# A change to a kernel

A Trainium2 kernel in raw Bass. Each change is traced through the code before it is run; then its result is given, and at the end why.

## The inputs

From the reference program:

~~~python
D_MODEL = 1024
BATCH = 1
SEQ = 512
DEPTH = 1
CHUNK = 64
Q_BLOCK = 128
FOX_HEADS = 8
FOX_HEAD_DIM = 64
FOX_WIDTH = FOX_HEADS * FOX_HEAD_DIM
DIFF_HEADS = 4
DIFF_HALF_DIM = 64
DIFF_HEAD_DIM = 2 * DIFF_HALF_DIM
DIFF_WIDTH = DIFF_HEADS * DIFF_HEAD_DIM
MIX_WIDTH = FOX_WIDTH + DIFF_WIDTH
IN_COLS = 3 * FOX_WIDTH + FOX_HEADS + 3 * DIFF_WIDTH
PEER_HEADS = 8
PEER_N_KEYS = 128
PEER_N_EXPERTS = PEER_N_KEYS * PEER_N_KEYS
PEER_HALF_DIM = 128
PEER_QUERY_DIM = 2 * PEER_HALF_DIM
PEER_TOPK = 16
PEER_TOKEN_BLOCK = 128
RMS_EPS = 1e-6
kernel_name = "hybrid_fox_diffattn_peer_block"
_drawn_inputs = setup_inputs
def setup_inputs(seed: int = 0) -> dict:
    key = jax.random.key(seed)
    ks = jax.random.split(key, 17)
    f32 = jnp.float32
    n = lambda k, shape, sc: jax.random.normal(k, shape, f32) * sc
    return {
        "x": n(ks[0], (BATCH, SEQ, D_MODEL), 1.0),
        "norm1_g": 1.0 + n(ks[1], (DEPTH, D_MODEL), 0.02),
        "w_in": n(ks[2], (DEPTH, D_MODEL, IN_COLS), D_MODEL ** -0.5),
        "b_f": 2.5 + n(ks[3], (DEPTH, FOX_HEADS), 0.5),
        "lambda_q1": n(ks[4], (DEPTH, DIFF_HALF_DIM), 0.1),
        "lambda_k1": n(ks[5], (DEPTH, DIFF_HALF_DIM), 0.1),
        "lambda_q2": n(ks[6], (DEPTH, DIFF_HALF_DIM), 0.1),
        "lambda_k2": n(ks[7], (DEPTH, DIFF_HALF_DIM), 0.1),
        "subln_g": 1.0 + n(ks[8], (DEPTH, DIFF_HEAD_DIM), 0.02),
        "w_out": n(ks[9], (DEPTH, MIX_WIDTH, D_MODEL), MIX_WIDTH ** -0.5),
        "norm2_g": 1.0 + n(ks[10], (DEPTH, D_MODEL), 0.02),
        "peer_w_q": n(ks[11], (DEPTH, D_MODEL, PEER_HEADS * PEER_QUERY_DIM), D_MODEL ** -0.5),
        "peer_sub_keys": n(ks[12], (DEPTH, PEER_HEADS, 2, PEER_N_KEYS, PEER_HALF_DIM), PEER_HALF_DIM ** -0.5),
        "peer_u": n(ks[13], (DEPTH, PEER_N_EXPERTS, D_MODEL), D_MODEL ** -0.5),
        "peer_v": n(ks[14], (DEPTH, PEER_N_EXPERTS, D_MODEL), 0.5),
        "final_g": 1.0 + n(ks[15], (D_MODEL,), 0.02),
    }
def setup_inputs(seed=0):
    import zlib
    import numpy as np
    out = dict(_drawn_inputs(seed))
    spreads = {}
    factors = {}
    for name, (base, spread) in spreads.items():
        noise = np.random.default_rng([zlib.crc32(name.encode()), seed]).standard_normal(out[name].shape)
        drawn = base * np.exp(spread * noise) if base else spread * noise
        out[name] = __import__('jax').numpy.asarray(drawn.astype(out[name].dtype))
    for name, factor in factors.items():
        out[name] = (out[name] * factor).astype(out[name].dtype)
    return out
~~~

## The kernel

This version passes the check below. Parts that the changes do not touch are left out, as marked.

~~~python
import math
from contextlib import ExitStack
import concourse.bass as bass
from concourse import mybir
F32 = mybir.dt.float32
I32 = mybir.dt.int32
U32 = mybir.dt.uint32
ALU = mybir.AluOpType
ACT = mybir.ActivationFunctionType
AX = mybir.AxisListType.X
P = 128
HALF_BANK = 256
BANK = 512
EPS = 1e-6
BIG = 1e30
HUGE = 3e38
LAMBDA_INIT = 0.8 - 0.6 * math.exp(-0.3 * 0)
GROUPS = [[0], [1, 2, 3]]
HOSTS = 1
SHARE_ATTEND = [1.5, 2.2, 3.3, 4.4]
SHARE_ROWS = (3.6, 3.6)
SHARE_COLS = (1.0, 2.2)
EARLY_HEADS = 3
TURN_LAG, VALUES_LAG = 3, 4
COLS = 4
U_RING = 4
V_RING = 4
# ... lines 28 to 33 stand in the diff
def weight_slabs(w_in, w_out, peer_w_q, heads):
    def rows(a):
        return a.reshape(-1, P, a.shape[1]).transpose(1, 0, 2).reshape(P, -1)
    starts = [base + c for base in (0, FOX, 2 * FOX, 3 * FOX + heads, 4 * FOX + heads, 5 * FOX + heads)
              for c in range(0, FOX, HALF_BANK)]
    d = w_out.shape[0]
    return ([rows(w_in[:, c:c + HALF_BANK]) for c in starts]
            + [rows(w_out[r:r + BANK, c:c + BANK]) for r in range(0, d, BANK) for c in range(0, d, BANK)]
            + [rows(peer_w_q[:, c:c + HALF_BANK]) for c in range(0, peer_w_q.shape[1], HALF_BANK)]
            + [rows(w_in[:, 3 * FOX:3 * FOX + heads])])
def build(nc, x, x_cols, g1_cols, slabs, f_cols, b_f, lambda_q1, lambda_k1, lambda_q2, lambda_k2, subln_g,
          norm2_g, sub_cols, peer_u, peer_v, peer_uv, final_g, out):
    _, SEQ, D = x.shape
    KC = D // P
    FH = b_f.shape[1]
    HD = lambda_q1.shape[1]
    DH = subln_g.shape[1]
    NDH = D // 2 // DH
    FW = FH * HD
    TILES = SEQ // P
# ... lines 54 to 56 left out
    SLAB = HALF_BANK
# ... lines 58 to 60 left out
    max_n = P * max(len(g) for g in GROUPS)
    in_kinds = []
    for kind, base in (("qa", 0), ("ka", FW), ("va", 2 * FW),
                       ("qb", 3 * FW + FH), ("kb", 4 * FW + FH), ("vb", 5 * FW + FH)):
        for c in range(0, FW, SLAB):
            in_kinds.append((kind, base + c, c))
    N_IN, N_OUT = len(in_kinds), (D // BANK) ** 2
# ... lines 68 to 75 left out
    def run_of(g, half):
        return [(t, it) for t in GROUPS[g] for it in items_of(half)]
# ... lines 78 to 82 left out
    halves = [(t, half) for g in range(len(GROUPS)) for half in range(2) for t in GROUPS[g]]
# ... lines 84 to 88 left out
    def parts_of(g, s):
        return list(range(len(GROUPS[g]))) if in_rows(g, s) else [0, 1]
    def turned(g, s):
        return len(GROUPS[g]) == 1 and in_kinds[s][0] not in ("va", "vb")
# ... lines 93 to 102 left out
    def share(p):
        kind, tiles = p[0], len(GROUPS[p[1]]) if len(p) > 1 and p[0] != "attend" else 1
        if kind == "attend":
            _, g, half, step = p
# ... lines 107 to 111 left out
        if kind in ("project", "query"):
            by_rows = in_rows(p[1], p[2]) if kind == "project" else tiles == 1
            if kind == "query" and by_rows and p[2] % 2:
                return 1
            return SHARE_ROWS[0] if by_rows else SHARE_COLS[0] + SHARE_COLS[1] * tiles
        return {"norm1": 4, "xT": 2, "forget": 6, "mix": 4, "mixT": 1, "turn": 1, "selq": 2, "norm2": 4, "hT": 2, "lambda": 1, "lamrow": 1, "keys": 1.0 * tiles}[kind]
    def woven(a, b):
# ... lines 119 to 124 left out
        return [p for _, p in sorted(placed(a) + placed(b), key=lambda x: x[0])]
    def normed(g, t):
        return [("norm1", g, t), ("xT", g, t)]
    def pieces_of(g):
        tiles, last = GROUPS[g], GROUPS[g][-1]
        ps = normed(g, tiles[0])
        fox_in = projections(g, 0, N_IN // 2)
        values_at = fox_in.index(("project", g, 4, 0))
        ps += fox_in[:values_at] + [("forget", g)] + fox_in[values_at:values_at + 1] + [("selq", g, tiles[0])] + fox_in[values_at + 1:]
# ... lines 134 to 138 left out
        for s in range(steps_of(g, 0)):
            fox += [("attend", g, 0, s)]
            fox += [("selq", g, t + 1) for t in tiles[:-1] if s == FH * tiles.index(t) + 2]
            fox += [("mixT", g, t, 0) for t in tiles[:-1] if s == over(t, 0) + 2]
        for s in range(steps_of(g, 1)):
            dif += [("attend", g, 1, s)]
            dif += [("mix", g, t) for t in tiles if s == over(t, 1)]
            dif += [("mixT", g, last, 0)] if s == 2 else []
            dif += [("mixT", g, t, 1) for t in tiles[:-1] if s == over(t, 1) + 3]
        ps += woven(fox, projections(g, N_IN // 2, N_IN))
        if g == 0:
            ps += [("lamrow",)]
        ps += woven(dif, [("outproj", g, s, t) for s in range(N_OUT // 2) for t in tiles])
        for s in range(N_OUT // 2, N_OUT):
            for t in tiles:
                if s == N_OUT // 2 and t == last:
                    ps += [("mixT", g, t, 1)]
                ps += [("outproj", g, s, t)]
                if s == N_OUT - 1 and t == tiles[0]:
                    ps += [("norm2", g, t)]
        ps += [("hT", g, tiles[0])]
        for t in tiles[1:]:
            ps += [("norm2", g, t), ("hT", g, t)]
        queries = []
        for hd in range(PH):
            queries += [("query", g, 2 * hd)]
            if hd > (1 if g == 0 else 0):
                queries += [("keys", g, hd - 1)]
            queries += [("query", g, 2 * hd + 1)]
            if g == 0 and hd == 0:
                queries += [("keys", g, hd)]
            if g + 1 < len(GROUPS) and hd in range(PH // 2, PH // 2 + len(GROUPS[g + 1]) - 1):
                queries += normed(g + 1, GROUPS[g + 1][hd - PH // 2 + 1])
# ... lines 172 to 178 left out
    AFTER = [[] for _ in range(SLOTS * GAPS)]
# ... lines 180 to 188 left out
    slab_order, slab_last_use = [], {}
    for p in ORDER:
# ... lines 191 to 193 left out
        elif kind in ("xT", "hT"):
            MM += [(kind, p[2], hf) for hf in range(2) if p[1] > 0 or kind == "hT"]
        elif kind in ("forget", "lamrow", "query"):
# ... lines 197 to 204 left out
        elif kind == "outproj":
            MM.append(p)
            slab_used = (p[1], N_IN + p[2])
        elif kind == "keys":
            MM += [("keys", p[2], t) for t in GROUPS[p[1]]]
        if kind == "query" and (len(GROUPS[p[1]]) > 1 or p[2] < 2 or p[2] % 2 == 0):
            slab_used = (p[1], N_IN + N_OUT + p[2] // 2)
        if slab_used is not None:
            if slab_used not in slab_last_use:
                slab_order.append(slab_used)
# ... lines 215 to 217 left out
    for p in ORDER:
        if p[0] in ("norm1", "mix", "norm2") and p[:2] != ("norm1", 0):
# ... lines 220 to 222 left out
            if kind != "mix":
                reader = ("xT" if kind == "norm1" else "hT", t, 1)
# ... lines 225 to 227 left out
    ON_SCALAR = ("project", "turn", "mixT", "hT", "query", "keys")
    with ExitStack() as ctx:
        def sb(name, shape, dt=F32):
            return ctx.enter_context(nc.sbuf_tensor(name, shape, dt))
        def sem(name):
            return ctx.enter_context(nc.semaphore(name))
        h = sb("h", [P, TILES, D])
        act_mem = sb("act_mem", [P, 4 * D])
        actT = act_mem[:, 0:KC * max_n].rearrange("p (c n) -> p c n", c=KC)
        causal = act_mem[:, KC * max_n:KC * max_n + SEQ]
        dist = act_mem[:, KC * max_n + SEQ:4 * D]
        store = sb("store", [P, PH * 2 * K1 + KC * max_n + KC * SEQ])
        key_sc = store[:, 0:HEADS * 2 * K1].rearrange("p (h k) -> p h k", k=2 * K1)
        q_at = PH * 2 * K1
        k_at = q_at + KC * max_n
        assert k_at + KC * SEQ >= HEADS * 2 * K1
        qT = store[:, q_at:k_at].rearrange("p (c n) -> p c n", c=KC)
        kv_t = store[:, k_at:k_at + KC * SEQ].rearrange("p (c n) -> p c n", c=KC)
        v_all = sb("v_all", [P, TILES, D])
        qyT = sb("qyT", [P, 3, max_n])
        w_ring = sb("w_ring", [P, W_RING, KC, SLAB])
# ... lines 249 to 253 left out
        map_mem = sb("map_mem", [P, 4 * D])
        s_maps = map_mem[:, 0:S_RING * SEQ].rearrange("p (s n) -> p s n", s=S_RING)
        pT = map_mem[:, S_RING * SEQ:4 * D].rearrange("p (s n) -> p s n", s=2)
# ... lines 257 to 260 left out
        g1c = sb("g1c", [P, KC])
# ... lines 262 to 265 left out
        wf = sb("wf", [P, KC, FH])
# ... lines 267 to 270 left out
        selq = sb("selq", [P, FH // 2, 2, P])
        caug = sb("caug", [P, SEQ])
# ... lines 273 to 308 left out
        slab_mem = [m[:, k * KC * SLAB:(k + 1) * KC * SLAB]
                    for m in (w_ring[:, :, :, :].rearrange("p s c n -> p (s c n)"),
                              v_ring[:, :, :].rearrange("p a b -> p (a b)"),
                              u_ring[:, :, :].rearrange("p a b -> p (a b)")) for k in range(2)]
        assert len(slab_mem) == EARLY_PLACES
        v_flat = v_all[:, :, :].rearrange("p a b -> p (a b)")
        w_flat = w_ring[:, :, :, :].rearrange("p s c n -> p (s c n)")
        ur_flat = u_ring[:, :, :].rearrange("p a b -> p (a b)")
        vr_flat = v_ring[:, :, :].rearrange("p a b -> p (a b)")
        row_mem = [m[:, k * 2 * D:(k + 1) * 2 * D]
                   for m in (v_flat, map_mem, ur_flat, vr_flat, w_flat, act_mem) for k in range(2)]
        EARLY_ROWS, FREED_ROWS = 4, 8
        assert len(row_mem) == ROW_RING
        def bank(name):
            return ctx.enter_context(nc.psum_tensor(name, [P, BANK], F32))
        acc = [bank("acc0"), bank("acc1")]
        mm = [bank("mm0"), bank("mm1"), acc[0]]
        sc_b = [bank("sc0"), bank("sc1"), acc[1]]
        tr_b = bank("tr")
        o_b = bank("o")
        x_in = [sem(f"x_in{t}") for t in range(TILES)]
        consts_in = sem("consts_in")
# ... lines 331 to 336 stand in the diff
        rstd2_ready = sem("rstd2_ready")
        slab_in = [sem(f"slab_in{i}") for i in range(EARLY_PLACES)]
        subk_in = sem("subk_in")
        pool_const = sem("pool_const")
        dve_const = sem("dve_const")
        mm_full = sem("mm_full")
        mm_copied = sem("mm_copied")
        mm_drained = sem("mm_drained")
        xs_ready = sem("xs_ready")
        act_norm = sem("act_norm")
        dve_chain = sem("dve_chain")
        eps_ready = sem("eps_ready")
        squared = sem("squared")
        norm_ask = sem("norm_ask")
        selq_ready = sem("selq_ready")
        sc_full, sc_drained = sem("sc_full"), sem("sc_drained")
        exp_done = sem("exp_done")
        comb_done = sem("comb_done")
        tr_full, tr_drained = sem("tr_full"), sem("tr_drained")
        pv_done = sem("pv_done")
# ... lines 357 to 375 left out
        def emptied(name):
            scalar = name[0] in ON_SCALAR
            count = sum((u[0] in ON_SCALAR) == scalar for u in MM[:mm_no[name] + 1])
            return (mm_copied if scalar else mm_drained), count
# ... lines 380 to 386 left out
        def slab_view(n, sl):
            w = slab_mem[slab_place(n)[0]]
            if N_IN <= sl < N_IN + N_OUT:
                return w.rearrange("p (c n) -> p c n", n=BANK)
            return w.rearrange("p (c n) -> p c n", c=KC)
# ... lines 392 to 397 left out
        def v_row(n, c):
            return row_mem[row_place(n, c)[0]][:, D:2 * D]
        def by_row(n, c):
            return GRP * n + GRP - 2 + c - (GRP - 2) * COLS + 1
        def pieces_in(n, grp, gap):
            return AFTER[(n * GRP + grp) * GAPS + gap]
        TK = 28
        TK_IDX = 25
        TK_NEG = 26
        PARTS = 9
        FIN = 3
        assert PARTS == GAPS
        block = ctx.enter_context(nc.Block())
        @block.sync
        def _(sp):
            sp.dma_start(g1c[:, :], g1_cols).then_inc(g1_in, 16)
            sp.dma_start(xs[:, :], x_cols).then_inc(xt_in, 16)
            def load_slab(n):
                g, sl = slab_order[n]
                place, before = slab_place(n)
# ... lines 418 to 424 stand in the diff
            sp.dma_start(wf[:, :, :].rearrange("p c n -> p (c n)"), f_cols).then_inc(consts_in, 16)
            sp.dma_start(bf[:, :], b_f.rearrange("a p -> p a")).then_inc(consts_in, 16)
            for i, v in enumerate((lambda_q1, lambda_q2, lambda_k1, lambda_k2)):
                sp.dma_start(lam_in[:, i, :], v).then_inc(consts_in, 16)
            sp.dma_start(sub_c[:, :], subln_g.rearrange("a p -> p a")).then_inc(consts_in, 16)
            for n in range(EARLY_PLACES - 1, N_IN):
                load_slab(n)
            sp.dma_start(g2b[:, :], norm2_g.broadcast_to([P, D])).then_inc(gains_in, 16)
            sp.dma_start(subkT[:, :, :].rearrange("p c n -> p (c n)"), sub_cols).then_inc(subk_in, 16)
            for n in range(N_IN, N_IN + N_OUT + 2):
                load_slab(n)
            for t in range(1, TILES):
                sp.dma_start(h[:, t, :], x[0, t * P:(t + 1) * P, :]).then_inc(x_in[t], 16)
            sp.dma_start(gfb[:, :], final_g.rearrange("(a n) -> a n", a=1).broadcast_to([P, D])).then_inc(out_done, 16)
            for n in range(N_IN + N_OUT + 2, len(slab_order)):
                load_slab(n)
            for t in range(TILES - 1):
                sp.wait_ge(fin_step, FIN * t + FIN)
                sp.dma_start(out[0, t * P:(t + 1) * P, :], fin[:, :]).then_inc(out_done, 16)
            sp.wait_ge(fin_step, FIN * TILES)
            sp.dma_start(out[0, SEQ - P:SEQ, BANK:D], fin[:, BANK:D]).then_inc(out_done, 16)
            sp.wait_ge(last_scaled, 1)
            sp.dma_start(out[0, SEQ - P:SEQ, 0:BANK], fin[:, 0:BANK]).then_inc(out_done, 16)
            sp.wait_ge(out_done, 16 * (TILES + 2))
        @block.gpsimd
        def _(pool):
# ... lines 451 to 471 left out
            def gather_row(n, c):
# ... lines 473 to 478 left out
                elif place == FREED_ROWS:
                    pool.wait_ge(mm_full, len(MM))
# ... lines 481 to 498 left out
                for c in range(TOPK):
                    gather_row(n, c)
        @block.tensor
        def _(pe):
            def mm_bank(name):
                n = mm_no[name]
                if n >= len(mm):
                    pe.wait_ge(*emptied(MM[n - len(mm)]))
                return mm[n % len(mm)]
            def transposes(name, src):
                b = mm_bank(name)
                for j in range(4):
                    last = nc.tensor.transpose(b[:, j * P:(j + 1) * P], src(j), ident[:, :])
                last.then_inc(mm_full, 1)
            def slab(g, sl):
                n = slab_order.index((g, sl))
                pe.wait_ge(slab_in[slab_place(n)[0]], 16 * slab_count(n))
                return slab_view(n, sl)
            def rows_out(name, j, w):
                bk = mm_bank(name)
# ... lines 519 to 524 stand in the diff
            def cols_out(name, n, w, q):
                bk = mm_bank(name)
                for c in range(KC):
# ... lines 528 to 533 stand in the diff
                    last = nc.tensor.transpose(bk[:, q * P:(q + 1) * P], staged[:, at, q * P:(q + 1) * P], ident[:, :])
                last.then_inc(mm_full, 1)
            def piece(kind, *p):
                if kind == "xT" and p[0] > 0:
                    pe.wait_ge(xs_ready, xs_no[("norm1", p[1])])
                    for hf in range(2):
# ... lines 540 to 546 stand in the diff
                        rows_out((kind, *p), q, w)
                    else:
                        cols_out((kind, *p), P * len(GROUPS[g]), w, q)
                elif kind == "turn":
                    g, sl = p
                    pe.wait_ge(*emptied(("project", g, sl, 0)))
                    turn((kind, *p), sl % 2)
                elif kind == "forget":
                    n = P * len(GROUPS[p[0]])
                    pe.wait_ge(consts_in, 16 * 7)
                    bk = mm_bank((kind, *p))
                    if p[0] == 0:
                        for c in range(KC):
                            last = nc.tensor.matmul(bk[:, 0:FH], actT[:, c, 0:P], wf[:, c, :], start=(c == 0), stop=(c == KC - 1))
                        last.then_inc(mm_full, 1)
                        pe.wait_ge(*emptied(("forget", 0)))
                        nc.tensor.transpose(mm_bank(("fturn", 0))[0:FH, 0:P], f_rows[:, :], ident[:, :]).then_inc(mm_full, 1)
                        return
                    for c in range(KC):
                        last = nc.tensor.matmul(bk[0:FH, 0:n], wf[:, c, :], actT[:, c, 0:n], start=(c == 0), stop=(c == KC - 1))
                    last.then_inc(mm_full, 1)
                elif kind == "lamrow":
                    pe.wait_ge(dve_const, 1)
                    nc.tensor.matmul(mm_bank(("lamrow",))[:, 0:1], ones_row[:, :], lam_s[0:1, 4:5],
                                     start=True, stop=True).then_inc(mm_full, 1)
                elif kind == "attend":
                    attend(*p)
                elif kind == "mixT":
                    g, t, hf = p
                    if hf == 0:
                        pe.wait_ge(o_drained, half_no[(t, 0)] + 1)
                    else:
                        pe.wait_ge(xs_ready, xs_no[("mix", t)])
                    transposes(("mixT", t, hf), lambda j: mix[:, (4 * hf + j) * P:(4 * hf + j + 1) * P])
                elif kind == "outproj":
                    g, sl, t = p
                    w = slab(g, N_IN + sl)
                    hf = sl * 2 // N_OUT
                    pe.wait_ge(*emptied(("mixT", t, hf)))
                    bk, j = mm_bank((kind, *p)), GROUPS[g].index(t)
                    for c in range(KC // 2):
                        last = nc.tensor.matmul(bk[:, :], qT[:, KC // 2 * hf + c, j * P:(j + 1) * P], w[:, c, :],
                                                start=(c == 0), stop=(c == KC // 2 - 1))
                    last.then_inc(mm_full, 1)
                elif kind == "hT":
                    for hf in range(2):
                        if p[0] == 0 and hf == 0:
                            pe.wait_ge(first_half, 1)
                        else:
                            pe.wait_ge(xs_ready, xs_no[("norm2", p[1])])
# ... lines 597 to 604 stand in the diff
                    else:
                        pe.wait_ge(*emptied(("query", g, c2 - 1)))
# ... lines 607 to 617 stand in the diff
                        last.then_inc(mm_full, 1)
            def attend(g, half, step):
                if step == 0:
                    pe.wait_ge(*emptied(("project", g, N_IN // 2 * (half + 1) - 1, len(GROUPS[g]) - 1)))
                if half == 0:
                    scores(g, half, step)
                    turned_map(g, half, step)
                else:
                    turned_map(g, half, step)
                    scores(g, half, step)
                values(g, half, step)
            def scores(g, half, step):
                if at_step(g, half, step):
                    t, it = at_step(g, half, step)
                    nk, j = P * (t + 1), GROUPS[g].index(t)
                    if it == 0:
                        pe.wait_ge(selq_ready, 2 * (t + 1))
                    for m in maps_of(it):
                        k = map_no[(t, m)]
                        if k >= len(sc_b):
# ... lines 638 to 641 left out
                        else:
                            lo, ch = HD * ((m - FH) % 2), KC // 2 + (m - FH) // 2
                        mo = nc.tensor.matmul(bk[:, 0:nk], qT[lo:lo + HD, ch, j * P:(j + 1) * P], kv_t[lo:lo + HD, ch, 0:nk],
                                              start=True, stop=(m >= FH))
                        if m < FH:
                            mo = nc.tensor.matmul(bk[:, 0:nk], selq[lo:lo + 40, m // 2, t % 2, :], caug[lo:lo + 40, 0:nk], start=False, stop=True)
                        mo.then_inc(sc_full, 1)
            def turned_map(g, half, step):
                if at_step(g, half, step - TURN_LAG):
# ... lines 651 to 659 left out
                    for q in range(t + 1):
                        last = nc.tensor.transpose(tr_b[:, q * P:(q + 1) * P], s_maps[:, slot, q * P:(q + 1) * P], ident[:, :])
                    last.then_inc(tr_full, 1)
            def values(g, half, step):
                if at_step(g, half, step - VALUES_LAG):
# ... lines 665 to 670 left out
                    col = HD * it if it < FH else DH * (it - FH)
                    vcol = col if it < FH else FW + col
                    for q in range(t + 1):
                        last = nc.tensor.matmul(o_b[:, col:col + w], pT[:, k % 2, q * P:(q + 1) * P], v_all[:, q, vcol:vcol + w],
                                                start=(q == 0), stop=(q == t))
                    last.then_inc(pv_done, 1)
            def peer_group(n, g0):
                for c in range(g0, g0 + COLS):
                    first = n % PH == 0 and c == 0
                    if first:
                        pe.wait_ge(acc_drained, 2 * (n // PH))
                    if first and n // PH == TILES - 1:
                        first = False
                        for half in range(2):
                            nc.tensor.matmul(acc[half][:, :], ident[:, :], h[:, TILES - 1, half * BANK:(half + 1) * BANK],
                                             start=True, stop=False)
                    place, lap = row_place(n, c)
                    pe.wait_ge(row_in[place], 16 * lap)
                    pe.wait_ge(diag_done, TOPK * n + c + 1 - HOSTED)
                    for half in range(2):
# ... lines 691 to 696 stand in the diff
            for tile in range(HOSTS):
                for n in range(PH * tile, PH * tile + PH):
                    for grp in range(GRP):
                        for gap in range(GAPS):
                            for p_ in pieces_in(n, grp, gap):
                                piece(*p_)
            for n in range(PH * HOSTS, HEADS):
                for grp in range(GRP):
                    peer_group(n, grp * COLS)
        @block.scalar
        def _(act):
            asked = [0]
            given = [0]
            def mm_wait(name):
                act.wait_ge(mm_full, mm_done(name))
                return mm[mm_no[name] % len(mm)]
            def four(b):
                return b[:, :].rearrange("p (c n) -> p c n", c=4)
            def root(dst, src, scale, count=None):
                asked[0] += 1
# ... lines 717 to 719 left out
            def norm_rows(kind, t, st):
                if xs_prev.get((kind, t)) is not None:
                    act.wait_ge(mm_full, mm_done(xs_prev[(kind, t)]))
# ... lines 723 to 730 left out
            def query_scale(knd, ch):
                return HD ** -0.5 if knd == "qa" else -(HD ** -0.5) / slopes[ch - KC // 2]
            def piece(kind, *p):
# ... lines 734 to 736 left out
                elif kind == "norm2":
                    if p[0] > 0:
                        act.wait_ge(*emptied(("outproj", p[0], N_OUT - 1, p[1])))
# ... lines 740 to 742 left out
                elif kind == "project":
                    g, sl, q = p
                    n = P * len(GROUPS[g])
                    knd, _, col = in_kinds[sl]
# ... lines 747 to 750 left out
                    if turned(g, sl):
                        nc.scalar.activation(staged[:, sl % 2, :], bk[:, 0:SLAB], ACT.Copy, scale=own).then_inc(mm_copied, 1)
                    elif knd in ("va", "vb"):
                        col += FW if knd == "vb" else 0
                        nc.scalar.activation(v_all[:, GROUPS[g][q], col:col + SLAB], bk[:, 0:SLAB], ACT.Copy, scale=own).then_inc(mm_copied, 1)
                    else:
                        ch = col // P + q + (KC // 2 if knd in ("qb", "kb") else 0)
                        if knd in ("ka", "kb"):
                            t0 = GROUPS[g][0] * P
# ... lines 760 to 762 left out
                elif kind == "turn":
                    g, sl = p
                    knd, _, col = in_kinds[sl]
                    bk = mm_wait((kind, *p))
                    for q in range(2):
                        ch = col // P + q + (KC // 2 if knd in ("qb", "kb") else 0)
                        if knd in ("ka", "kb"):
                            last = nc.scalar.activation(kv_t[:, ch, 0:P], bk[:, q * P:(q + 1) * P], ACT.Copy)
                        else:
                            last = nc.scalar.activation(qT[:, ch, 0:P], bk[:, q * P:(q + 1) * P], ACT.Copy, scale=query_scale(knd, ch))
                    last.then_inc(mm_copied, 1)
                elif kind == "mixT":
                    g, t, hf = p
                    j = GROUPS[g].index(t)
                    bk = mm_wait(("mixT", t, hf))
                    if hf == 0:
# ... lines 779 to 782 left out
                elif kind == "hT":
                    g, t = p
                    j = GROUPS[g].index(t)
                    for hf in range(2):
                        bk = mm_wait(("hT", t, hf))
                        nc.scalar.activation(actT[:, 4 * hf:4 * hf + 4, j * P:(j + 1) * P], four(bk), ACT.Copy).then_inc(mm_copied, 1)
                    if g == 0:
                        act.wait_ge(*emptied(("outproj", g, N_OUT - 1, t)))
                        norm_rows("norm2", t, 4)
                elif kind == "query":
                    g, c2 = p
                    n = P * len(GROUPS[g])
                    bk = mm_wait((kind, *p))
                    if len(GROUPS[g]) > 1 or c2 < 2:
                        nc.scalar.activation(qyT[:, c2 % 3, 0:n], bk[:, 0:n], ACT.Copy).then_inc(mm_copied, 1)
                    elif c2 % 2 == 0:
                        nc.scalar.activation(staged[:, c2 // 2 % 2, :], bk[:, 0:SLAB], ACT.Copy).then_inc(mm_copied, 1)
                    else:
                        for q in range(2):
                            last = nc.scalar.activation(qyT[:, (c2 - 1 + q) % 3, 0:n], bk[:, q * P:(q + 1) * P], ACT.Copy)
                        last.then_inc(mm_copied, 1)
                elif kind == "keys":
                    g, hd = p
                    for t in GROUPS[g]:
                        bk = mm_wait(("keys", hd, t))
                        if g == 0:
                            act.wait_ge(rstd2_ready, 1)
                        nc.scalar.activation(key_sc[:, PH * t + hd, :], bk[:, 0:2 * K1], ACT.Copy,
# ... lines 811 to 816 left out
                elif kind == "forget":
                    n = P * len(GROUPS[p[0]])
# ... lines 819 to 907 left out
        def _(dve):
# ... lines 909 to 911 left out
            def link(ins):
                chain[0] += 1
                ins.then_inc(dve_chain, 1)
                dve.wait_ge(dve_chain, chain[0])
# ... lines 916 to 919 left out
            def mm_wait(name):
                dve.wait_ge(mm_full, mm_done(name))
# ... lines 922 to 929 left out
            def piece(kind, *p):
                if kind == "norm1":
# ... lines 932 to 937 left out
                    link(nc.vector.reciprocal(stat[:, 2:3], stat[:, 1:2]))
                    nc.vector.tensor_scalar(xs[:, :], h[:, t, :], stat[:, 2:3], None, ALU.mult).then_inc(xs_ready, 1)
                elif kind == "xT":
                    g, t = p
                    j = GROUPS[g].index(t)
                    if j == 0 and g > 0:
                        dve.wait_ge(mm_full, mm_done(("query", g - 1, 2 * PH - 1)))
                    for hf in range(2 if g else 0):
                        bk = mm_wait(("xT", t, hf))
                        nc.vector.tensor_tensor(out=actT[:, 4 * hf:4 * hf + 4, j * P:(j + 1) * P], in0=four(bk),
                                                in1=g1c[:, 4 * hf:4 * hf + 4].unsqueeze(2).broadcast_to([P, 4, P]),
                                                op=ALU.mult).then_inc(mm_drained, 1)
                elif kind == "forget":
                    g, = p
                    n, t0 = P * len(GROUPS[g]), P * GROUPS[g][0]
# ... lines 953 to 959 left out
                    dve.wait_ge(*emptied(("forget", g) if g else ("fturn", 0)))
                    from_act(nc.vector.scalar_tensor_tensor(out=e_f[:, 0:n], in0=z_f[:, 0:n], scalar=-1.0, in1=z_f[:, 0:n],
                                                            op0=ALU.mult, op1=ALU.max), 2)
                    link(nc.vector.scalar_tensor_tensor(out=z_f[:, 0:n], in0=z_f[:, 0:n], scalar=0.0, in1=e_f[:, 0:n],
                                                        op0=ALU.min, op1=ALU.subtract))
                    init = 0.0 if t0 == 0 else c_all[:, t0 - 1:t0]
                    link(nc.vector.tensor_tensor_scan(c_all[:, t0:t0 + n], ones[0:FH, :].broadcast_to([FH, n]), z_f[:, 0:n],
                                                      init, ALU.mult, ALU.add))
                    for lo in (0, HD):
                        link(nc.vector.tensor_scalar(caug[lo:lo + FH, t0:t0 + n], c_all[:, t0:t0 + n], -1.0, None, ALU.mult))
                elif kind == "selq":
# ... lines 971 to 973 left out
                    for odd in range(2):
                        own = HD * odd + 32
                        nc.vector.tensor_tensor(out=selq[own:own + FH, :, t % 2, :],
# ... lines 977 to 979 left out
                elif kind == "lambda":
                    link(nc.vector.tensor_tensor(out=lam_in[:, 0:2, :], in0=lam_in[:, 0:2, :], in1=lam_in[:, 2:4, :], op=ALU.mult))
                    from_act(nc.vector.tensor_reduce(lam_s[0:1, 0:2], lam_in[:, 0:2, :], AX, ALU.add))
                    link(nc.vector.tensor_tensor(out=lam_s[0:1, 5:6], in0=lam_s[0:1, 3:4], in1=lam_s[0:1, 2:3], op=ALU.subtract))
                    link(nc.vector.tensor_scalar(sub_c[:, :], sub_c[:, :], 1.0 - LAMBDA_INIT, None, ALU.mult))
                    nc.vector.tensor_scalar(lam_s[0:1, 4:5], lam_s[0:1, 5:6], LAMBDA_INIT, None, ALU.subtract).then_inc(dve_const, 1)
                elif kind == "lamrow":
                    bk = mm_wait(("lamrow",))
                    nc.vector.tensor_copy(neglam[:, :], bk[:, 0:1]).then_inc(mm_drained, 1)
                    dve.wait_ge(*emptied(("lamrow",)))
                elif kind == "attend":
                    attend(*p)
                elif kind == "mix":
                    g, t = p
                    dve.wait_ge(pv_done, item_no[(t, ITEMS - 1)] + 1)
                    if t > 0:
                        dve.wait_ge(mm_full, mm_done(("mixT", t - 1, 1)))
                    link(nc.vector.reciprocal(rinv[t % 2][:, FH:MAPS], rowsum[t % 2][:, FH:MAPS]))
                    firsts = rinv[t % 2][:, FH:MAPS].rearrange("p (a b) -> p a b", b=2)[:, :, 0:1]
                    nc.vector.tensor_tensor(out=mix[:, FW:D].rearrange("p (a n) -> p a n", a=NDH),
                                            in0=o_b[:, :].rearrange("p (a n) -> p a n", a=NDH),
                                            in1=firsts.broadcast_to([P, NDH, DH]), op=ALU.mult).then_inc(o_drained, 1)
                    dve.wait_ge(o_drained, half_no[(t, 1)] + 1)
                    if xs_prev[("mix", t)] is not None:
                        dve.wait_ge(mm_full, mm_done(xs_prev[("mix", t)]))
                    link(nc.vector.tensor_tensor(out=xs[:, 0:FW], in0=mix[:, FW:D], in1=mix[:, FW:D], op=ALU.mult))
                    from_act(nc.vector.tensor_reduce(stat[:, 8:8 + NDH], xs[:, 0:FW].rearrange("p (a n) -> p a n", a=NDH),
                                                     AX, ALU.add))
                    link(nc.vector.reciprocal(rinv[t % 2][:, 0:NDH], stat[:, 12:12 + NDH]))
# ... lines 1009 to 1011 left out
                elif kind == "outproj":
                    g, sl, t = p
                    bk = mm_wait((kind, *p))
                    if sl >= N_OUT // 2:
                        dve.wait_ge(*emptied(("outproj", g, sl - N_OUT // 2, t)))
                    hs = h[:, t, sl % 2 * BANK:(sl % 2 + 1) * BANK]
                    nc.vector.tensor_tensor(out=hs, in0=bk[:, :], in1=hs, op=ALU.add).then_inc(mm_drained, 1)
                    if g == 0 and sl >= N_OUT - 2:
                        if sl == N_OUT - 2:
                            dve.wait_ge(gains_in, 16)
                        dve.wait_ge(*emptied((kind, *p)))
                        lo = sl % 2 * BANK
                        nc.vector.tensor_tensor(out=xs[:, lo:lo + BANK], in0=h[:, t, lo:lo + BANK], in1=g2b[:, lo:lo + BANK],
                                                op=ALU.mult).then_inc(first_half if sl == N_OUT - 2 else xs_ready, 1)
                elif kind == "norm2":
                    g, t = p
                    dve.wait_ge(*emptied(("outproj", g, N_OUT - 1, t)))
# ... lines 1029 to 1033 left out
                    link(nc.vector.reciprocal(rstd2[:, t:t + 1], stat[:, 5:6]))
                    nc.vector.scalar_tensor_tensor(out=xs[:, :], in0=h[:, t, :], scalar=rstd2[:, t:t + 1], in1=g2b[:, :],
                                                   op0=ALU.mult, op1=ALU.mult).then_inc(xs_ready, 1)
            def attend(g, half, step):
# ... lines 1038 to 1050 left out
                if half == 1 and at_step(g, half, step - 1):
# ... lines 1052 to 1055 left out
                    link(nc.vector.reciprocal(inv[:, m2:m2 + 1], sums[:, m2:m2 + 1]))
                    link(nc.vector.scalar_tensor_tensor(out=inv[:, m1:m1 + 1], in0=sums[:, m1:m1 + 1], scalar=neglam[:, 0:1],
# ... lines 1058 to 1062 left out
                if half == 0 and at_step(g, half, step - VALUES_LAG):
                    t, it = at_step(g, half, step - VALUES_LAG)
                    if it == FH - 1:
                        dve.wait_ge(pv_done, item_no[(t, FH - 1)] + 1)
                        link(nc.vector.reciprocal(rinv[t % 2][:, 0:FH], rowsum[t % 2][:, 0:FH]))
                        if t > 0:
                            dve.wait_ge(mm_full, mm_done(("mixT", t - 1, 0)))
                        nc.vector.tensor_tensor(out=mix[:, 0:FW].rearrange("p (a n) -> p a n", a=FH),
                                                in0=o_b[:, :].rearrange("p (a n) -> p a n", a=FH),
# ... lines 1072 to 1075 left out
            def topk_first(n, par):
                dve.wait_ge(*emptied(("keys", n % PH, n // PH)))
# ... lines 1078 to 1143 left out
            def topk_gates(n, par):
                def after(k):
                    after_topk(n, k)
                dve.wait_ge(gexp_done, n + 1)
                nc.vector.reciprocal(gsum[:, :], gsum[:, :]).then_inc(topk_step, 1)
                after(27)
                nc.vector.tensor_scalar(gate[:, par, :], gexp[:, :], gsum[:, 0:1], None, ALU.mult).then_inc(topk_step, 1)
                after(28)
# ... lines 1152 to 1201 left out
                nc.vector.tensor_tensor(out=stat[:, 10:11], in0=stat[:, 8:9], in1=stat[:, 9:10], op=ALU.add).then_inc(fin_step, 1)
                dve.wait_ge(fin_root, t + 1)
                nc.vector.reciprocal(fin_inv[:, :], stat[:, 7:8]).then_inc(fin_step, 1)
                dve.wait_ge(fin_step, FIN * t + 2)
                dve.wait_ge(last_made, 2)
                nc.vector.tensor_scalar(fin[:, BANK:D], fin[:, BANK:D], fin_inv[:, 0:1], None, ALU.mult).then_inc(fin_step, 1)
            def fin_tile(t):
                dve.wait_ge(v_used, PH * TOPK * (t + 1))
                dve.nop(nofuse=True)
                dve.wait_ge(out_done, 16 * (t + 1))
                dve.nop(nofuse=True)
                for half in range(2):
                    cols = slice(half * BANK, (half + 1) * BANK)
                    ht = h[:, t, cols] if isinstance(t, int) else h[:, bass.ds(t, 1), cols].rearrange("p a n -> p (a n)")
                    nc.vector.tensor_tensor(out=fin[:, cols], in0=acc[half][:, :], in1=ht, op=ALU.add).then_inc(acc_drained, 1)
                dve.wait_ge(acc_drained, 2 * t + 2)
                nc.vector.tensor_tensor_reduce(out=xs[:, :], in0=fin[:, :], in1=fin[:, :], scale=1.0, scalar=0.0,
                                               op0=ALU.mult, op1=ALU.add, accum_out=stat[:, 6:7]).then_inc(fin_step, 1)
                dve.wait_ge(fin_root, t + 1)
                nc.vector.reciprocal(fin_inv[:, :], stat[:, 7:8]).then_inc(fin_step, 1)
# ... lines 1222 to 1232 stand in the diff
                nc.vector.tensor_tensor(out=actT[:, 4 * hf:4 * hf + 4, 0:P],
                                        in0=xs[:, hf * BANK:(hf + 1) * BANK].rearrange("p (c n) -> p c n", c=4),
                                        in1=g1c[:, 4 * hf:4 * hf + 4].unsqueeze(2).broadcast_to([P, 4, P]),
                                        op=ALU.mult).then_inc(xt_ready, 1)
            dve.wait_ge(pool_const, 6)
            for lo in (0, HD):
                nc.vector.memset(caug[lo + 32:lo + 40, :], 1.0)
                nc.vector.tensor_copy(selq[lo:lo + FH, :, :, :],
                                      half_of(lo // HD).unsqueeze(2).unsqueeze(3).broadcast_to([FH, FH // 2, 2, P]))
            nc.vector.tensor_copy(iota_f[:, :], iota_i[:, :])
            link(nc.vector.tensor_copy(dist[:, :], fin[:, 0:SEQ].bitcast(I32)))
            link(nc.vector.scalar_tensor_tensor(out=dist[:, :], in0=dist[:, :], scalar=-1.0, in1=dist[:, :], op0=ALU.mult, op1=ALU.max))
            link(nc.vector.tensor_scalar(dist[0:CHUNK, SEQ - CHUNK:SEQ], dist[0:CHUNK, SEQ - CHUNK:SEQ], BIG, None, ALU.add))
            for p_ in BEFORE:
                piece(*p_)
            def topk_all(n, par):
# ... lines 1249 to 1257 stand in the diff
                        topk_second(n + 1, 1 - par, part)
                elif grp == 3:
                    topk_gates(n + 1, 1 - par)
            hn_tile(0)
            topk_all(0, 0)
            for tile in range(HOSTS):
                if tile:
                    hn_tile(tile)
                for n in range(PH * tile, PH * tile + PH):
                    par = n % 2
                    for grp in range(GRP):
                        k = GRP * n + grp
                        behind = ((k - 1) // GRP, (k - 1) // GRP % 2, (k - 1) % GRP * COLS)
                        for gap in range(GAPS):
                            c = gap // 2
                            if grp == 1:
                                topk_second(n + 1, 1 - par, gap)
                            elif gap == GAPS - 1:
                                next_head(n, par, grp)
                            if gap % 2 == 0 and gap < GAPS - 1:
# ... lines 1278 to 1289 left out
                dve.wait_ge(*emptied(MM[-1]))
                dve.wait_ge(*emptied(next(u for u in reversed(MM) if u[0] not in ON_SCALAR)))
                for half in range(2):
                    link(nc.vector.memset(acc[half][:, :], 0.0))
            for n in range(PH * HOSTS, HEADS):
# ... lines 1295 to 1297 left out
                for grp in range(GRP):
# ... lines 1299 to 1310 left out
                    elif grp == 3:
                        if n + 1 < HEADS:
                            topk_gates(n + 1, 1 - par)
# ... lines 1314 to 1317 left out
_INS = ['x', 'x_cols', 'g1_cols', 'slabs', 'f_cols', 'b_f', 'lambda_q1', 'lambda_k1', 'lambda_q2', 'lambda_k2', 'subln_g',
        'norm2_g', 'sub_cols', 'peer_u', 'peer_v', 'peer_uv', 'final_g']
def kernel(**inputs):
# ... lines 1321 to 1327 left out
    given['slabs'] = _np.stack(packed[:-1])
# ... lines 1329 to 1343 left out
~~~

## The check

Each version is built for the chip and then run in the instruction-level simulator with its race detector on. The run must end, and the outputs must be finite and agree with the reference within bounds. A version can fail by a data race, a semaphore race, a deadlock, NaN or inf, wrong values, a read of memory that it has not written, or a refusal by the build. The simulator fills memory that was never written with NaN and refuses most reads of bytes that still belong to an earlier tile.

## Change 1, to the kernel above

~~~diff
--- before.py
+++ after.py
@@ -28,6 +28,7 @@
 W_RING = 2
 EARLY_PLACES = 6
 EARLY_SLABS = 16
+WARM_UPS = 12
 S_RING = 6
 ROW_RING = 12
 FOX = 512
@@ -331,6 +332,8 @@
         g1_in = sem("g1_in")
         xt_in = sem("xt_in")
         xt_ready = sem("xt_ready")
+        first_slab = sem("first_slab")
+        zeros_ready = sem("zeros_ready")
         rstd_ready = sem("rstd_ready")
         gains_in = sem("gains_in")
         first_half = sem("first_half")
@@ -418,7 +421,9 @@
                 if before >= 0:
                     sp.wait_ge(mm_full, slab_last_use[slab_order[before]] + 1)
                 sp.dma_start(slab_mem[place], slabs[sl]).then_inc(slab_in[place], 16)
-            load_slab(0)
+            mid = KC * SLAB // 2
+            sp.dma_start(slab_mem[0][:, 0:mid], slabs[slab_order[0][1]][:, 0:mid]).then_inc(first_slab, 16)
+            sp.dma_start(slab_mem[0][:, mid:2 * mid], slabs[slab_order[0][1]][:, mid:2 * mid]).then_inc(slab_in[0], 16)
             sp.dma_start(h[:, 0, :], x[0, 0:P, :]).then_inc(x_in[0], 16)
             for n in range(1, EARLY_PLACES - 1):
                 load_slab(n)
@@ -519,6 +524,10 @@
                 for c in range(KC):
                     if name[1:3] == (0, 0) and c % 4 == 0:
                         pe.wait_ge(xt_ready, c // 4 + 1)
+                        if c:
+                            pe.wait_ge(slab_in[0], 16)
+                        else:
+                            pe.wait_ge(first_slab, 16)
                     last = nc.tensor.matmul(bk[:, 0:SLAB], actT[:, c, j * P:(j + 1) * P], w[:, c, :],
                                             start=(c == 0), stop=(c == KC - 1))
                 last.then_inc(mm_full, 1)
@@ -528,6 +537,17 @@
                     last = nc.tensor.matmul(bk[:, 0:n], w[:, c, q * P:(q + 1) * P], actT[:, c, 0:n],
                                             start=(c == 0), stop=(c == KC - 1))
                 last.then_inc(mm_full, 1)
+            def first_query():
+                w = slab(0, N_IN + N_OUT)
+                bks = [mm_bank(("query", 0, c2)) for c2 in range(2)]
+                for hf in range(2):
+                    pe.wait_ge(*emptied(("hT", 0, hf)))
+                    for c2 in range(2):
+                        for c in range(4 * hf, 4 * hf + 4):
+                            last = nc.tensor.matmul(bks[c2][:, 0:P], w[:, c, c2 * P:(c2 + 1) * P], actT[:, c, 0:P],
+                                                    start=(c == 0), stop=(c == KC - 1))
+                        if hf:
+                            last.then_inc(mm_full, 1)
             def turn(name, at):
                 bk = mm_bank(name)
                 for q in range(2):
@@ -540,7 +560,7 @@
                         transposes(("xT", p[1], hf), lambda j: xs[:, (4 * hf + j) * P:(4 * hf + j + 1) * P])
                 elif kind == "project":
                     g, sl, q = p
-                    w = slab(g, sl)
+                    w = slab(g, sl) if (g, sl) != slab_order[0] else slab_view(0, sl)
                     if g > 0:
                         pe.wait_ge(*emptied(("xT", GROUPS[g][0], 1)))
                     if in_rows(g, sl):
@@ -597,8 +617,12 @@
                         transposes(("hT", p[1], hf), lambda j: xs[:, (4 * hf + j) * P:(4 * hf + j + 1) * P])
                 elif kind == "query":
                     g, c2 = p
+                    if g == 0 and c2 < 2:
+                        if c2 == 0:
+                            first_query()
+                        return
                     pe.wait_ge(*emptied(("hT", GROUPS[g][-1], 1)))
-                    if len(GROUPS[g]) > 1 or c2 < 2:
+                    if len(GROUPS[g]) > 1:
                         cols_out((kind, *p), P * len(GROUPS[g]), slab(g, N_IN + N_OUT + c2 // 2), c2 % 2)
                     elif c2 % 2 == 0:
                         rows_out((kind, *p), 0, slab(g, N_IN + N_OUT + c2 // 2))
@@ -607,11 +631,14 @@
                         turn((kind, *p), c2 // 2 % 2)
                 elif kind == "keys":
                     g, hd = p
-                    pe.wait_ge(*emptied(("query", g, 2 * hd + 1)))
+                    if (g, hd) != (0, 0):
+                        pe.wait_ge(*emptied(("query", g, 2 * hd + 1)))
                     pe.wait_ge(subk_in, 16)
                     for j, t in enumerate(GROUPS[g]):
                         bk = mm_bank(("keys", hd, t))
                         for sd in range(2):
+                            if (g, hd) == (0, 0):
+                                pe.wait_ge(*emptied(("query", 0, sd)))
                             c2 = 2 * hd + sd
                             last = nc.tensor.matmul(bk[:, sd * K1:(sd + 1) * K1], qyT[:, c2 % 3, j * P:(j + 1) * P], subkT[:, c2, :],
                                                     start=True, stop=True)
@@ -691,6 +718,9 @@
                         last = nc.tensor.matmul(acc[half][:, :], diag[:, c % COLS, :], v_row(n, c)[:, half * BANK:(half + 1) * BANK],
                                                 start=first, stop=(n % PH == PH - 1 and c == TOPK - 1))
                     last.then_inc(v_used, 1)
+            pe.wait_ge(zeros_ready, 1)
+            for _ in range(WARM_UPS):
+                nc.tensor.matmul(o_b[:, 0:P], caug[:, 0:P], caug[:, 0:P], start=True, stop=True)
             pe.wait_ge(pool_const, 6)
             for p_ in BEFORE:
                 piece(*p_)
@@ -1222,11 +1252,12 @@
                 dve.wait_ge(fin_step, FIN * t + 2)
                 nc.vector.scalar_tensor_tensor(out=fin[:, :], in0=fin[:, :], scalar=fin_inv[:, 0:1], in1=gfb[:, :],
                                                op0=ALU.mult, op1=ALU.mult).then_inc(fin_step, 1)
+            nc.vector.memset(caug[:, :], 0.0).then_inc(zeros_ready, 1)
             nc.vector.memset(ones[:, :], 1.0)
             nc.vector.memset(ones_row[:, :], 1.0)
             nc.vector.memset(eps[:, :], EPS).then_inc(eps_ready, 1)
-            nc.vector.memset(selq[:, :, :, :], 0.0)
-            link(nc.vector.memset(caug[:, :], 0.0))
+            link(nc.vector.memset(selq[:, :, :, :], 0.0))
+            dve.wait_ge(zeros_ready, 1)
             dve.wait_ge(g1_in, 16)
             dve.wait_ge(xt_in, 16)
             for hf in range(2):
@@ -1249,9 +1280,10 @@
                 topk_first(n, par)
                 for part in range(PARTS):
                     topk_second(n, par, part)
-                topk_gates(n, par)
             def next_head(n, par, grp):
                 if grp == 0:
+                    if n == 0:
+                        topk_gates(n, par)
                     topk_first(n + 1, 1 - par)
                 elif grp == 1:
                     for part in range(PARTS):
~~~

### Trace

1. The hunks in order.
- A constant `WARM_UPS = 12`.
- Two semaphores, `first_slab` and `zeros_ready`.
- Slab 0 arrives as two DMAs split at `mid`; the halves raise `first_slab` and `slab_in[0]`.
- `rows_out` gains waits at c = 0 and c = 4 for the names whose `name[1:3]` is (0, 0).
- `first_query` is new: queries (0,0) and (0,1) accumulate together in two `mm` banks.
- `project` takes slab 0 by `slab_view` without the slab wait.
- `query` of group 0, c2 < 2, is routed to `first_query`.
- `keys` (0,0) waits per sub-key.
- PE gains 12 matmuls reading `caug[:, 0:P]` and writing `o_b[:, 0:P]`.
- On DVE the `caug` memset moves first and raises `zeros_ready`; the `selq` memset becomes the linked one.
- `topk_gates(0, 0)` moves from `topk_all` to `next_head` at grp 0.

2. Slab split. KC = 1024/128 = 8 and SLAB = 256, so `mid` = 1024, which holds chunks c = 0..3 in the `(c n)` layout; the second half holds c = 4..7. At c = 0 PE waits `xt_ready` 1 and `first_slab` 16; at c = 4 it waits `xt_ready` 2 and `slab_in[0]` 16. Does the later count on place 0 still hold? `slab_in[0]` gains 16 on the first lap as before, and a reload waits for `slab_last_use[...] + 1` in `mm_full`, which the last of the eight matmuls raises after both halves have been waited for. No reuse can meet the first lap's wait early.

3. Does `rows_out` see (0, 0) under some other name? A query by rows in group 0 has even c2 >= 2, giving (0, 2) and up. Only `("project", 0, 0, 0)` matches, and group 0 has a single tile, so its q-type slab is made by rows. The skipped `slab()` wait is replaced exactly there.

4. `first_query`. MM order around it is hT hf0, hT hf1, query 0, query 1, keys 0: in the printed `queries` list nothing stands between the two queries when hd = 0. With three banks, query 1 takes the bank three units back, which is hT hf0's, and `mm_bank` waits for that to be emptied; query 0 waits for the unit before hT hf0. The two accumulations lie in different banks, so one group's `start` at c = 0 cannot clear the other's bits: the Trainium skill's PSUM page puts a clear at one bank by the written quadrants. Each unit raises `mm_full` once, at hf = 1, in the order c2 = 0, then 1, matching MM. Could these waits close a cycle? They need only ACT's hT copies, which need `mm_full` from transposes already issued. No cycle appears.

5. `keys` (0,0): `emptied(("query", 0, sd))` precedes each read of `qyT[:, sd, ...]`, which ACT wrote for that c2. For sd = 1 the wait is the old one. Covered.

6. `topk_gates`. Before head 0's first group nothing has been gated: at k = 0 the group behind would be number -1. `next_head(0, 0, 0)` runs at the last gap of grp 0, calling gates for head 0 before `topk_first(1, 1)`, so step numbers 27 and 28 of head 0 still precede head 1's. Lines 1278 to 1289, where the group behind is weighed, are left out; the printed order gives no early read.

7. DVE start. `caug` memset, `ones`, `ones_row`, `eps`, then the linked `selq`; after that `zeros_ready` >= 1 orders the `caug` memset itself before the later writes on DVE. Partition starts 32 and 96 for the ones rows are unchanged.

8. Warm-ups, output side. fp32 operands from SBUF, a [128, 128] output in PSUM, K = 128: legal. `o_b` is next written by `values`, also on PE, with `start=(q == 0)`; the skill's TensorE page has matmuls start and complete in program order. DVE reads `o_b` only after `pv_done`. The junk zeros reach nobody.

9. Warm-ups, input side. `pe.wait_ge(zeros_ready, 1)` orders the memset before the reads. Who next writes those bytes? DVE: `nc.vector.memset(caug[lo + 32:lo + 40, :], 1.0)` for lo = 0 and 64, so partitions 32..39 and 96..103, every column, including columns 0..127 that all twelve matmuls read as both operands. What holds that memset behind the matmuls? DVE's waits between are `dve_chain` (its own), `zeros_ready` (its own), `g1_in` and `xt_in` (the first two DMAs on the sync queue, with no wait before them) and `pool_const` 6.

10. Could `pool_const` carry an order from PE? The Pool lines that raise it are left out, but PE itself executes `pe.wait_ge(pool_const, 6)` after the warm-ups and before any printed increment; the warm-up matmuls carry no `then_inc`. PE therefore signals nothing to anyone before `pool_const` is complete, so no Pool wait could stand on the warm-ups. The write-after-read pair is unordered.

11. Would the values suffer? The result of the warm-ups is discarded, and ones against zeros stay finite, so no output would change. The access pair is still a conflict between two engines on the same SBUF bytes. The old code had no such exposure: PE's first read of `caug` was in `scores`, well after `selq_ready`.

12. Weighing. The slab halves, the interleaved queries and the later gates close on printed waits. The one fault met is at the very start: PE's reads of `caug[32:40, 0:128]` and `caug[96:104, 0:128]` against DVE's memset to 1.0, with nothing from PE to DVE between them. The forecast is a data race reported on `caug`; the remaining doubt is whether timing in the simulator keeps the pair apart for a detector that looks only at overlap.

Verdict before the run: it fails with a data race (chance of passing: 14 in 100).

### Result

The version failed with a data race.

~~~text
RaceCondition: Single-core race (core 0)
WRITE(caug) without proper synchronization with prior op READ(caug) which is PE instruction #12, but this WRITE is only synchronized with PE instructions through #0.
Prior Instruction I-2772 :  PE Matmult out=[dt.float32@o_set:[[512, 128], [1, 128]]] in=[dt.float32@caug_set:[[512, 128], [1, 128]], dt.float32@caug_set:[[512, 128], [1, 128]]] start_tensor_calc=True stop_tensor_calc=True tile_size=(128, 128) tile_position=(0, 0) 
Current Instruction I-7899 : DVE Memset wait:S[pool_const]>=6 out=[dt.float32@caug_set+16384:[[512, 8], [1, 512]]] mode=Const constant=1065353216 
~~~

## Why change 1 failed

Another version passed the same check. Against the failing version:

~~~diff
--- before.py
+++ after.py
@@ -720,7 +720,7 @@
                     last.then_inc(v_used, 1)
             pe.wait_ge(zeros_ready, 1)
             for _ in range(WARM_UPS):
-                nc.tensor.matmul(o_b[:, 0:P], caug[:, 0:P], caug[:, 0:P], start=True, stop=True)
+                nc.tensor.matmul(o_b[:, 0:P], map_mem[:, 0:P], map_mem[:, 0:P], start=True, stop=True)
             pe.wait_ge(pool_const, 6)
             for p_ in BEFORE:
                 piece(*p_)
@@ -1252,12 +1252,12 @@
                 dve.wait_ge(fin_step, FIN * t + 2)
                 nc.vector.scalar_tensor_tensor(out=fin[:, :], in0=fin[:, :], scalar=fin_inv[:, 0:1], in1=gfb[:, :],
                                                op0=ALU.mult, op1=ALU.mult).then_inc(fin_step, 1)
-            nc.vector.memset(caug[:, :], 0.0).then_inc(zeros_ready, 1)
+            nc.vector.memset(map_mem[:, 0:P], 0.0).then_inc(zeros_ready, 1)
             nc.vector.memset(ones[:, :], 1.0)
             nc.vector.memset(ones_row[:, :], 1.0)
             nc.vector.memset(eps[:, :], EPS).then_inc(eps_ready, 1)
-            link(nc.vector.memset(selq[:, :, :, :], 0.0))
-            dve.wait_ge(zeros_ready, 1)
+            nc.vector.memset(selq[:, :, :, :], 0.0)
+            link(nc.vector.memset(caug[:, :], 0.0))
             dve.wait_ge(g1_in, 16)
             dve.wait_ge(xt_in, 16)
             for hf in range(2):
~~~

The warm-ups `nc.tensor.matmul(o_b[:, 0:P], caug[:, 0:P], caug[:, 0:P], ...)` read `caug` on all 128 partitions, and carry no `then_inc`. DVE later runs `nc.vector.memset(caug[lo + 32:lo + 40, :], 1.0)`, after printed waits on `dve_chain`, `zeros_ready`, `g1_in`, `xt_in` and `pool_const`. PE signals none of these before its own `pe.wait_ge(pool_const, 6)`, which follows the warm-ups. So nothing orders PE's reads before DVE's write. The message names that pair: PE #12, the last of 12 matmuls, against the memset of 8 partitions to 1065353216 (1.0), with PE known only through #0. The offset 16384 over a row of 512 is partition 32, the lo = 0 trip.

The repair makes the warm-ups read `map_mem[:, 0:P]`, zeroed by the memset that raises `zeros_ready`, and returns `caug` to its linked memset. That cures the `caug` pair: PE no longer reads `caug` early. Writers of `map_mem` in omitted lines cannot be checked here.

The deciding rule, that engines synchronize only through semaphores, is in the Trainium skill's architecture page. On a chip the order is equally missing, but the matmuls' result in `o_b` is overwritten by `values` with `start=(q == 0)`, so zeros or ones read make no difference to the output (not run).

The trace in hindsight. Steps 9 and 10 decided it: step 9 found the two partition ranges and listed DVE's waits, step 10 showed that PE signals nothing before `pool_const` is complete. Step 11's point that no output would change agrees with the code. Step 6 rested in part on left-out lines, as it says. The result settles the doubt in step 12: the checker objects to the missing order itself, reporting PE known only through #0. Step 4's "They need only ACT's hT copies" is too narrow: by the step's own account query 0 also waits for the unit before hT hf0, and `first_query` waits for its slab's load in `slab(0, N_IN + N_OUT)`. Its finding of no cycle stands, since the version that passed keeps those lines.

To carry over. When a change adds early dummy reads of a buffer on one engine, list every later writer of those bytes on other engines and find the semaphore that the reading engine raises after the reads and the writer waits for, directly or through another engine that carries the order; a wait that orders the first write before the reads does nothing for the next write.
